# A change to a kernel

A Trainium2 kernel in Tile for eight cores. Each change is traced through the code before it is run; then its result is given, and at the end why.

## The inputs

From the reference program:

~~~python
D_MODEL = 1024
BATCH = 1
SEQ = 1024
DEPTH = 1
POOL_GROUPS = 4
POOL_WINDOWS = (2, 4, 8, 16)
POOL_GROUP_W = 128
POOL_W = POOL_GROUPS * POOL_GROUP_W
POOL_OUT_GROUP_W = D_MODEL // POOL_GROUPS
ATTN_HEADS = 16
HEAD_DIM = 64
ATTN_W = ATTN_HEADS * HEAD_DIM
Q_BLOCK = 128
N_BRANCH = 2
IN_W = POOL_W + 3 * ATTN_W + ATTN_HEADS + N_BRANCH * D_MODEL
PEER_HEADS = 8
N_KEYS = 128
N_EXPERTS = N_KEYS * N_KEYS
PEER_HALF = 128
PEER_KEY_DIM = 2 * PEER_HALF
PEER_TOPK = 16
TOK_CHUNK = 128
N_MOD = 6
EPS = 1e-6
NEG_INF = -1e30
kernel_name = "hybrid_pool_fox_peer_adaln_block"
_drawn_inputs = setup_float32
def setup_float32(seed: int = 0) -> dict:
    key = jax.random.key(0)
    ks = jax.random.split(key, 20)
    nrm = jax.random.normal
    d = D_MODEL
    x = nrm(ks[0], (BATCH, SEQ, d), jnp.float32)
    c = nrm(ks[1], (BATCH, d), jnp.float32)
    w_mod = nrm(ks[2], (DEPTH, d, N_MOD * d), jnp.float32) * (0.5 * d ** -0.5)
    b_mod = nrm(ks[3], (DEPTH, N_MOD * d), jnp.float32) * 0.02
    norm1_g = 1.0 + 0.02 * nrm(ks[4], (DEPTH, d), jnp.float32)
    w_in = nrm(ks[5], (DEPTH, d, IN_W), jnp.float32) * d ** -0.5
    b_f = jax.random.uniform(ks[6], (DEPTH, ATTN_HEADS), jnp.float32, 1.0, 4.0)
    w_pool = nrm(ks[7], (DEPTH, POOL_GROUPS, POOL_GROUP_W, POOL_OUT_GROUP_W), jnp.float32) * POOL_GROUP_W ** -0.5
    pool_scale = 1.0 + 0.02 * nrm(ks[8], (DEPTH, d), jnp.float32)
    w_out = nrm(ks[9], (DEPTH, d, d), jnp.float32) * d ** -0.5
    norm2_g = 1.0 + 0.02 * nrm(ks[10], (DEPTH, d), jnp.float32)
    peer_w_query = nrm(ks[11], (DEPTH, d, PEER_HEADS * PEER_KEY_DIM), jnp.float32) * d ** -0.5
    peer_sub_keys = nrm(ks[12], (DEPTH, PEER_HEADS, 2, N_KEYS, PEER_HALF), jnp.float32) * PEER_HALF ** -0.5
    peer_u = nrm(ks[13], (DEPTH, N_EXPERTS, d), jnp.float32) * d ** -0.5
    peer_v = nrm(ks[14], (DEPTH, N_EXPERTS, d), jnp.float32) * PEER_HEADS ** -0.5
    final_g = 1.0 + 0.02 * nrm(ks[15], (d,), jnp.float32)
    return {"x": x, "c": c, "w_mod": w_mod, "b_mod": b_mod, "norm1_g": norm1_g,
            "w_in": w_in, "b_f": b_f, "w_pool": w_pool, "pool_scale": pool_scale,
            "w_out": w_out, "norm2_g": norm2_g, "peer_w_query": peer_w_query,
            "peer_sub_keys": peer_sub_keys, "peer_u": peer_u, "peer_v": peer_v,
            "final_g": final_g}
def setup_float32(seed=0):
    import zlib
    import numpy as np
    out = dict(_drawn_inputs(seed))
    spreads = {}
    factors = {'norm1_g': 5.014, 'pool_scale': 19.243, 'norm2_g': 31.448, 'final_g': 7.76}
    for name, (base, spread) in spreads.items():
        noise = np.random.default_rng([zlib.crc32(name.encode()), seed]).standard_normal(out[name].shape)
        drawn = base * np.exp(spread * noise) if base else spread * noise
        out[name] = __import__('jax').numpy.asarray(drawn.astype(out[name].dtype))
    for name, factor in factors.items():
        out[name] = (out[name] * factor).astype(out[name].dtype)
    return out
def setup_inputs():
    return {k: jnp.asarray(v).astype(jnp.bfloat16) for k, v in setup_float32(0).items()}
~~~

## The kernel

This version passes the check below. Parts that the changes do not touch are left out, as marked.

~~~python
import numpy as np
import ml_dtypes
import concourse.bass as bass
from concourse import mybir
from concourse.kernels.custom_comms import mesh
ALL = ("core_a", "core_b", "hbm")
G = [list(range(8))]
F32 = mybir.dt.float32
BF = mybir.dt.bfloat16
U32 = mybir.dt.uint32
AF = mybir.ActivationFunctionType
OP = mybir.AluOpType
AX = mybir.AxisListType
# ... lines 14 to 21 stand in the diff
        "peer_u": (None, ALL, None),
        "peer_v": (None, ALL, None),
    }
def _tables():
    bf = ml_dtypes.bfloat16
    ident = np.eye(128, dtype=np.float32).astype(bf)
    tri = np.where(np.arange(128)[None, :] <= np.arange(128)[:, None], 0.0, -1e30).astype(bf)
    iota = np.broadcast_to(np.arange(128, dtype=np.float32), (128, 128)).astype(bf)
    ones = np.ones((128, 128), dtype=bf)
    triu = (np.arange(128)[:, None] <= np.arange(128)[None, :]).astype(np.float32).astype(bf)
    cst = np.concatenate([ident, tri, iota, ones, triu], axis=1)
# ... lines 33 to 44 left out
    return cst, fsel, band
def kernel(tc, ins, outs):
    nc = tc.nc
    V, S, P, T, SY = nc.vector, nc.scalar, nc.gpsimd, nc.tensor, nc.sync
    cst_np, fsel_np, band_np = _tables()
    cst_d = nc.inline_tensor(cst_np, name="cst_tab")
    fsel_d = nc.inline_tensor(fsel_np, name="fsel_tab")
    band_d = nc.inline_tensor(band_np, name="band_tab")
    with tc.sbuf_pool(name="arena", bufs=1) as pool, tc.psum_pool(name="ps", bufs=1) as psp:
        def at(off_k, shape, dt, name, bufs=1):
            return pool.tile(shape, dt, name=name, tag=name, offset=int(off_k * K), bufs=bufs)
        misc = [192 * K]
        def keep(shape, dt, name):
            n = int(np.prod(shape[1:])) * mybir.dt.size(dt)
            o = misc[0]
            misc[0] += (n + 31) // 32 * 32
            return pool.tile(shape, dt, name=name, tag=name, offset=o, bufs=1)
        def psa(shape, dt, name):
            return psp.tile(shape, dt, name=name, tag="a", bufs=4)
        def psb(shape, dt, name):
            return psp.tile(shape, dt, name=name, tag="b", bufs=2)
# ... lines 66 to 89 stand in the diff
        kz = [at(128.5, [128, 1024], BF, "kz0"), at(130.5, [128, 1024], BF, "kz1")]
# ... lines 91 to 206 stand in the diff
            t = psa([128, 512], F32, name)
            for k in range(8):
                T.matmul(t[:], lhsT=w[:, k, 0:128], rhs=hA[:, k, hf * 512:(hf + 1) * 512],
                         start=(k == 0), stop=(k == 7))
# ... lines 211 to 246 stand in the diff
                if i:
                    terms = [(0, i, 0), (1, i, 0), (0, i - 1, 1), (1, i - 1, 1)]
                else:
                    terms = [(0, 0, 2), (0, 0, 3), (1, 0, 2)]
                for n, (s_, ti, b) in enumerate(terms):
                    T.matmul(t[:, i % 4, :], lhsT=ut[:, s_, ti, :], rhs=band[:, b, :], start=(n == 0),
                             stop=(n == len(terms) - 1))
            (S.copy if hf else V.tensor_copy)(out=tk(pl, hf), in_=t[:].rearrange("p i t -> p (i t)"))
        fx = keep([128, 2, 8, 2], F32, "fx")
        fe = keep([128, 8, 2], F32, "fe")
# ... lines 257 to 264 stand in the diff
            for a in range(2):
                V.tensor_tensor_scan(out=fx[:, 1, :, a], data0=ones[:, 0:8], data1=fx[:, 0, :, a], initial=0.0,
                                     op0=OP.mult, op1=OP.add)
            V.tensor_tensor(out=fx[:, 1], in0=fx[:, 1], in1=fx[:, 0], op=OP.subtract)
            V.tensor_copy(out=fb[:, 0], in_=fx[:])
            V.tensor_tensor(out=fb[:, 1], in0=fx[:], in1=fb[:, 0], op=OP.subtract)
            for s_ in range(2):
                for a in range(2):
                    c0 = 64 * (1 - a)
                    for c1 in (c0, c0 + 32):
                        li = V.tensor_copy(out=lz[:, s_, :, :, c1], in_=fb[:, s_, :, :, a])
            return li
        def frows():
            fps = psb([128, 1024], F32, "fps")
            for i in range(8):
                for n, (s_, kd) in enumerate(((0, 0), (0, 1), (1, 0), (1, 1))):
                    T.matmul(fps[:, i * 128:(i + 1) * 128], lhsT=lz[:, s_, kd, i, :], rhs=(ones if kd else triu),
                             start=(n == 0), stop=(n == 3))
            fhi = at(172, [128, 1024], BF, "fhi")
            S.copy(out=fhi[:], in_=fps[:])
            V.scalar_tensor_tensor(out=kz[0][64:128], in0=fhi[64:128], scalar=fsel[64:128, 0:1], in1=fps[64:128],
# ... lines 286 to 294 stand in the diff
            T.matmul(t2[:], lhsT=wpool[:], rhs=pl[:, cs], start=True, stop=True)
# ... lines 296 to 315 stand in the diff
        sps_, st_, p_, ptp_, pt_ = {}, {}, {}, {}, {}
        def s_mm(n):
            i, a = units[n]
            L = (i + 1) * 128
            D = L - 128
            sps = sps_[n] = psb([128, 1024], F32, "sps")
            for o in range(0, D, 512):
                w = min(512, D - o)
                T.matmul(sps[:, o:o + w], lhsT=qz[a][:, D:L], rhs=kz[a][:, o:o + w], start=True, stop=True)
            T.matmul(sps[:, D:L], lhsT=qz[a][:, D:L], rhs=kz[a][:, D:L], start=True, stop=False)
            T.matmul(sps[:, D:L], lhsT=ident, rhs=tri, start=False, stop=True)
        def s_max(n):
            L = (units[n][0] + 1) * 128
            st = st_[n] = pool.tile([128, 4], F32, name="st", tag="st", offset=(174 * K), bufs=6)
            V.tensor_reduce(out=st[:, 0:1], in_=sps_[n][:, 0:L], axis=AX.X, op=OP.max, negate=True)
        def s_exp(n):
            L = (units[n][0] + 1) * 128
            p = p_[n] = at(162.25, [128, 1024], BF, "p", bufs=4)
            S.activation(out=p[:, 0:L], in_=sps_[n][:, 0:L], func=AF.Exp, bias=st_[n][:, 0:1],
                         accum_out=st_[n][:, 1:2])
        def s_norm(n):
            L = (units[n][0] + 1) * 128
            st, p = st_[n], p_[n]
            V.reciprocal(out=st[:, 2:3], in_=st[:, 1:2])
            P.tensor_scalar(out=p[:, 0:L], in0=p[:, 0:L], scalar1=st[:, 2:3], scalar2=0.5, op0=OP.mult, op1=OP.mult)
        def p_tr(n):
            i, a = units[n]
            ptp = psa([128, 8, 128], BF, "ptp")
            for j in range(i + 1):
                T.transpose(ptp[:, j, :], p_[n][:, j * 128:(j + 1) * 128], ident)
            pt = pt_[n] = at(154.25, [128, 8, 128], BF, "pt", bufs=3)
            (V.tensor_copy if a else S.copy)(out=pt[:, 0:i + 1, :], in_=ptp[:, 0:i + 1, :])
        def p_v(n):
            i, a = units[n]
            if a == 0:
                ybs[i] = psa([128, 128], F32, "ybp")
            for j in range(i + 1):
                T.matmul(ybs[i][:], lhsT=vz[a][:, j, :], rhs=pt_[n][:, j, :], start=(a == 0 and j == 0),
                         stop=(a == 1 and j == i))
        def y_out(i):
            cs = slice(i * 128, i * 128 + 128)
            yt = at(151.25, [128, 128], F32, "yt", bufs=2)
            V.scalar_tensor_tensor(out=yt[:], in0=tgb[:, cs], scalar=1.0, in1=ybs[i][:], op0=OP.add, op1=OP.mult)
            P.tensor_tensor(out=ysend[:, i, :], in0=yaG[:, cs], in1=yt[:], op=OP.add)
        gz = {}
        def gate_mm(nm, hf, k0):
            if k0 == 0:
                gz[nm] = psa([128, 512], F32, "z" + nm)
            for k in range(k0, k0 + 2):
# ... lines 365 to 371 stand in the diff
        gate("ga", 1)
        E = mybir.EngineType
        N = len(units)
        with tc.manual_schedule(engines={E.PE, E.Activation, E.DVE, E.Pool}):
            for n in range(N + 6):
                if n < N:
                    s_mm(n)
                    s_max(n)
                    s_exp(n)
                if 1 <= n <= N:
                    s_norm(n - 1)
                if n >= 6 and units[n - 6][1] == 1:
                    y_out(units[n - 6][0])
                if n >= 1 and work:
                    work.pop(0)()
                if 3 <= n < N + 3:
# ... lines 388 to 393 stand in the diff
        xtp = psa([128, 8, 128], BF, "xtp")
        for k in range(8):
            T.transpose(xtp[:, k, :], xt[:, k * 128:(k + 1) * 128], ident)
        S.copy(out=xT[:], in_=xtp[:])
        UT = at(0, [128, 16, 8, 128], BF, "UT")
        skT = at(60, [128, 16, 128], BF, "skT")
        for b in range(2):
            tp = psa([128, 8, 128], BF, "tp")
            for k in range(8):
                T.transpose(tp[:, k, :], skr[:, b * 8 + k, :], ident)
            nc.any.tensor_copy(out=skT[:, b * 8:b * 8 + 8, :], in_=tp[:])
        uev = []
        def utrans(j, eng, big=False):
            ur = urs[j] if j < 8 else at(144, [128, 1024], BF, "ur2", bufs=8)
            if j >= 8:
                SY.dma_start(out=ur[:], in_=ins["peer_u"][0, j * 128:(j + 1) * 128, :])
            tp = (psb if big else psa)([128, 8, 128], BF, "tp")
            for k in range(8):
                T.transpose(tp[:, k, :], ur[:, k * 128:(k + 1) * 128], ident)
            def ev(e):
                {"S": S.copy, "V": V.tensor_copy}[e](out=UT[:, j], in_=tp[:])
            if eng:
                ev(eng)
            else:
                uev.append(ev)
        for j in range(6):
            utrans(j, "SV"[j % 2])
        S.activation(out=warm[:], in_=ysend[:, 0, 0:1], func=AF.Sqrt, scale=0.0, bias=epsT[:])
        x1 = keep([128, 8, 128], F32, "x1")
        sq2 = at(112, [128, 8, 128], BF, "sqn2")
        xg = at(114, [128, 8, 128], F32, "xg")
        for m in range(8):
            t = psa([128, 128], F32, "prj")
            for r in range(8):
                T.matmul(t[:], lhsT=wout[:, r, m * 128:(m + 1) * 128],
                         rhs=yrecv[:, r, :], start=(r == 0), stop=(r == 7))
            V.scalar_tensor_tensor(out=x1[:, m, :], in0=t[:], scalar=gt1[:, m:m + 1], in1=xT[:, m, :],
                                   op0=OP.mult, op1=OP.add)
            S.activation(out=sq2[:, m, :], in_=x1[:, m, :], func=AF.Square)
            P.tensor_scalar(out=xg[:, m, :], in0=x1[:, m, :], scalar1=g2s[:, m:m + 1], scalar2=None, op0=OP.mult)
        ssp = psa([128, 128], F32, "n2ss")
        for k in range(8):
            T.matmul(ssp[:], lhsT=ones, rhs=sq2[:, k, :], start=(k == 0), stop=(k == 7))
        for j in range(6, 12):
            utrans(j, None, big=j in (6, 7))
        rr2 = keep([128, 128], F32, "rr2")
        S.activation(out=rr2[:], in_=ssp[:], func=AF.Sqrt, bias=epsT[:], scale=1.0 / 1024)
        V.reciprocal(out=rr2[:], in_=rr2[:])
        h2T = keep([128, 2, 8, 64], BF, "h2T")
        for kh in range(2):
            ks = slice(4 * kh, 4 * kh + 4)
            V.tensor_tensor(out=xg[:, ks, :], in0=xg[:, ks, :], in1=rr2[:].unsqueeze(1).broadcast_to([128, 4, 128]),
                            op=OP.mult)
        for k in range(8):
            o, i_ = h2T[:, :, k, :], xg[:, k, :].rearrange("p (h t) -> p h t", h=2)
            if k < 4:
                S.activation(out=o, in_=i_, func=AF.Identity, bias=sh2[:, k:k + 1])
            else:
                V.tensor_scalar(out=o, in0=i_, scalar1=sh2[:, k:k + 1], scalar2=None, op0=OP.add)
        for n, f in enumerate(uev):
            f("SV"[n % 2])
        hall = at(64, [128, 8, 2, 8, 64], BF, "hall")
        mesh.tile_mesh_allgather_device(tc, hall[:].rearrange("p r h k t -> p r (h k t)"),
                                        h2T[:].rearrange("p h k t -> p (h k t)"), "R p f -> S p R f",
                                        replica_groups=G)
        qpT = at(56, [128, 16, 128], BF, "qpT")
        sc = at(160, [128, 16, 128], F32, "sc")
        def qmm(b):
            t = psa([128, 4, 128], F32, "qp")
# ... lines 463 to 469 stand in the diff
            t = psa([128, 4, 128], F32, "scp")
            for m in range(4):
                hp = b * 4 + m
                T.matmul(t[:, m, :], lhsT=qpT[:, hp, :], rhs=skT[:, hp, :], start=True, stop=True)
            S.copy(out=sc[:, b * 4:b * 4 + 4, :], in_=t[:])
        for b in range(4):
            qmm(b)
            if b:
                smm(b - 1)
# ... lines 479 to 481 left out
        ic16 = keep([128, 16, 16], BF, "ic16")
        P.tensor_copy(out=ic16[:], in_=iota[:, 0:16].unsqueeze(2).broadcast_to([128, 16, 16]))
        io8 = at(176, [128, 128, 8], BF, "io8")
        P.tensor_copy(out=io8[:], in_=iota.unsqueeze(2).broadcast_to([128, 128, 8]))
        Vt = at(32, [128, 16, 1024], BF, "Vt")
        for q in range(4):
            SY.dma_start(out=Vt[:, q * 4:q * 4 + 4, :],
                         in_=ins["peer_v"][0, q * 512:(q + 1) * 512, :].rearrange("(j p) d -> p j d", p=128))
# ... lines 490 to 492 left out
        for hp in range(16):
            wk = at(168, [128, 128], F32, "wk", bufs=2)
            V.max(out=v16[:, hp, 0:8], in_=sc[:, hp, :])
            V.max_index(out=i16[:, hp, 0:8], in_max=v16[:, hp, 0:8], in_values=sc[:, hp, :])
            V.match_replace(out=wk[:], in_to_replace=v16[:, hp, 0:8], in_values=sc[:, hp, :], imm_value=NEG)
            V.max(out=v16[:, hp, 8:16], in_=wk[:])
            V.max_index(out=i16[:, hp, 8:16], in_max=v16[:, hp, 8:16], in_values=wk[:])
        ib = at(188, [128, 16, 16], BF, "ib")
        V.tensor_copy(out=ib[:], in_=i16[:])
        ibv = ib[:].rearrange("p (h s) r -> p h s r", s=2)
        ibx = []
        for s_ in range(2):
            t = at(80 + 4 * s_, [128, 8, 16, 16], BF, "ibx%d" % s_)
            S.copy(out=t[:], in_=ibv[:, :, s_, :].unsqueeze(3).broadcast_to([128, 8, 16, 16]))
            ibx.append(t)
# ... lines 508 to 510 left out
        V.tensor_tensor(out=cd[:, :, 0:64].rearrange("p h (a b) -> p h a b", a=8),
                        in0=s1[:, :, 0:8].unsqueeze(3).broadcast_to([128, 8, 8, 8]),
                        in1=s2[:, :, 0:8].unsqueeze(2).broadcast_to([128, 8, 8, 8]), op=OP.add)
        V.tensor_tensor(out=cd[:, :, 64:72], in0=s1[:, :, 0:1].broadcast_to([128, 8, 8]), in1=s2[:, :, 8:16], op=OP.add)
        V.tensor_tensor(out=cd[:, :, 72:80], in0=s2[:, :, 0:1].broadcast_to([128, 8, 8]), in1=s1[:, :, 8:16], op=OP.add)
        gv = at(191, [128, 8, 16], F32, "gv")
        gi = at(191.5, [128, 8, 16], U32, "gi")
        for h in range(8):
            wk = at(169, [128, 80], F32, "wk2", bufs=2)
# ... lines 520 to 525 left out
        V.tensor_tensor(out=gm[:], in0=gv[:], in1=gv[:, :, 0:1].broadcast_to([128, 8, 16]), op=OP.subtract)
        S.activation(out=gm[:], in_=gm[:], func=AF.Exp)
        gs = keep([128, 8], F32, "gs")
        V.tensor_reduce(out=gs[:], in_=gm[:], axis=AX.X, op=OP.add)
        V.reciprocal(out=gs[:], in_=gs[:])
        gb16 = at(166.5, [128, 128], BF, "gb16")
        V.tensor_tensor(out=gb16[:].rearrange("p (h k) -> p h k", h=8), in0=gm[:],
                        in1=gs[:].unsqueeze(2).broadcast_to([128, 8, 16]), op=OP.mult)
        gif = gi[:].rearrange("p h k -> p (h k)")
        aI = at(160.5, [128, 128], U32, "aI")
        V.tensor_single_scalar(out=aI[:], in_=gif, scalar=3, op=OP.logical_shift_right)
        bI = at(161, [128, 128], U32, "bI")
        V.tensor_single_scalar(out=bI[:], in_=gif, scalar=7, op=OP.bitwise_and)
        pos = at(161.5, [128, 128], F32, "pos")
        V.tensor_copy(out=pos[:], in_=gif)
        m0 = at(162, [128, 128], F32, "m0")
        V.tensor_scalar(out=m0[:], in0=pos[:], scalar1=64.0, scalar2=None, op0=OP.is_lt)
        m2 = at(162.5, [128, 128], F32, "m2")
        V.tensor_scalar(out=m2[:], in0=pos[:], scalar1=72.0, scalar2=None, op0=OP.is_ge)
        af = at(163, [128, 128], F32, "af")
        V.tensor_tensor(out=af[:], in0=aI[:], in1=m0[:], op=OP.mult)
        t1 = at(163.5, [128, 128], F32, "t1")
        V.scalar_tensor_tensor(out=t1[:], in0=pos[:], scalar=-64.0, in1=m2[:], op0=OP.add, op1=OP.mult)
        ab = at(164, [128, 128], BF, "ab")
        V.tensor_tensor(out=ab[:], in0=af[:], in1=t1[:], op=OP.add)
        bf_ = at(164.25, [128, 128], F32, "bf_")
        V.tensor_tensor(out=bf_[:], in0=bI[:], in1=m0[:], op=OP.mult)
        V.tensor_tensor(out=m0[:], in0=m0[:], in1=m2[:], op=OP.add)
        V.tensor_scalar(out=m0[:], in0=m0[:], scalar1=-1.0, scalar2=1.0, op0=OP.mult, op1=OP.add)
        V.scalar_tensor_tensor(out=t1[:], in0=pos[:], scalar=-56.0, in1=m0[:], op0=OP.add, op1=OP.mult)
        bb = at(164.75, [128, 128], BF, "bb")
        V.tensor_tensor(out=bb[:], in0=bf_[:], in1=t1[:], op=OP.add)
        rank = []
        for s_, rk in ((0, ab), (1, bb)):
            eq = at(168 + 4 * s_, [128, 8, 16, 16], BF, "eq%d" % s_)
            V.tensor_tensor(out=eq[:],
                            in0=rk[:].rearrange("p (h k) -> p h k", h=8).unsqueeze(2).broadcast_to([128, 8, 16, 16]),
                            in1=ic16[:].unsqueeze(1).broadcast_to([128, 8, 16, 16]), op=OP.is_equal)
            V.tensor_tensor(out=eq[:], in0=eq[:], in1=ibx[s_][:], op=OP.mult)
            for w in (8, 4, 2):
                V.tensor_tensor(out=eq[:, :, 0:w, :], in0=eq[:, :, 0:w, :], in1=eq[:, :, w:2 * w, :], op=OP.add)
            iib = at(166 + 0.25 * s_, [128, 8, 16], BF, "iib%d" % s_)
            V.tensor_tensor(out=iib[:], in0=eq[:, :, 0, :], in1=eq[:, :, 1, :], op=OP.add)
            rank.append(iib)
        trp = psa([128, 3, 128], BF, "trp")
        T.transpose(trp[:, 0, :], rank[0][:].rearrange("p h k -> p (h k)"), ident)
        T.transpose(trp[:, 1, :], rank[1][:].rearrange("p h k -> p (h k)"), ident)
        T.transpose(trp[:, 2, :], gb16[:], ident)
        prT = keep([128, 3, 128], BF, "prT")
        V.tensor_copy(out=prT[:], in_=trp[:])
        wrecv = []
        for hf in range(2):
            ws = at(144 + 16 * hf, [128, 128, 64], BF, "ws%d" % hf)
            for t8 in range(8):
                tk0 = hf * 64 + t8 * 8
                def bc(n):
                    return prT[:, n, tk0:tk0 + 8].unsqueeze(1).broadcast_to([128, 128, 8])
                o2 = at(178, [128, 128, 8], BF, "o2", bufs=2)
                o1 = at(182, [128, 128, 8], BF, "o1", bufs=2)
                V.tensor_tensor(out=o2[:], in0=io8[:], in1=bc(1), op=OP.is_equal)
                V.tensor_tensor(out=o1[:], in0=io8[:], in1=bc(0), op=OP.is_equal)
                V.tensor_tensor(out=o1[:], in0=o1[:], in1=bc(2), op=OP.mult)
                for q2 in range(2):
                    wp = psa([128, 4, 128], F32, "wp")
                    for q in range(4):
                        T.matmul(wp[:, q, :], lhsT=o2[:, :, q2 * 4 + q], rhs=o1[:, :, q2 * 4 + q], start=True, stop=True)
                    dst = ws[:, :, t8 * 8 + q2 * 4:t8 * 8 + q2 * 4 + 4].rearrange("p i t -> p t i")
                    S.copy(out=dst, in_=wp[:])
            wr = at(80 + 16 * hf, [128, 8, 16, 64], BF, "wr%d" % hf)
            mesh.tile_mesh_alltoall_device(tc, wr[:].rearrange("p r j t -> p r (j t)"),
                                           ws[:].rearrange("p (s j) t -> p s (j t)", s=8), replica_groups=G)
            wrecv.append(wr)
        act = at(112, [128, 16, 2, 8, 64], BF, "act")
        for hf in range(2):
            for j in range(16):
                t = psb([128, 8, 64], F32, "g1")
                for k in range(8):
                    T.matmul(t[:], lhsT=UT[:, j, k, :], rhs=hall[:, :, hf, k, :],
                             start=(k == 0), stop=(k == 7))
                S.activation(out=act[:, j, hf], in_=t[:], func=AF.Gelu)
        fg = vecs[:, 16:24]
        def bk(ap, n):
            return ap.unsqueeze(2).broadcast_to([128, 8, n])
        for hf in range(2):
            for j in range(16):
                V.tensor_tensor(out=act[:, j, hf], in0=act[:, j, hf], in1=wrecv[hf][:, :, j, :], op=OP.mult)
        pieces = [(0, 0, 64), (1, 0, 32), (1, 32, 16), (1, 48, 16)]
        def gemm2(pi, hooks={}):
            hf, o, n = pieces[pi]
            rs = at((176, 184, 188, 190)[pi], [128, 8, 8, n], BF, "rs%d" % pi)
            for m in range(8):
                if m in hooks:
                    hooks[m]()
                t = psa([128, 8, n], F32, "g2")
                for j in range(16):
                    T.matmul(t[:], lhsT=Vt[:, j, m * 128:(m + 1) * 128], rhs=act[:, j, hf, :, o:o + n],
                             start=(j == 0), stop=(j == 15))
                S.copy(out=rs[:, :, m, :], in_=t[:])
            ro = at((160, 168, 172, 174)[pi], [128, 8, 8, n], BF, "ro%d" % pi)
            mesh.tile_mesh_alltoall_device(tc, ro[:].rearrange("p r m t -> p r (m t)"),
                                           rs[:].rearrange("p s m t -> p s (m t)"), replica_groups=G)
            return ro
        def final(pi, ro):
# ... lines 629 to 637 left out
            def f0():
                if pi < len(pieces) - 1:
                    V.tensor_reduce(out=x2[:], in_=ro[:].rearrange("p r m t -> p m t r"), axis=AX.X, op=OP.add)
# ... lines 641 to 666 left out
        S.activation(out=warm[:], in_=act[:, 15, 1, 7, 63:64], func=AF.Sqrt, scale=0.0, bias=epsT[:])
# ... lines 668 to 676 left out
~~~

## The check

Each version is built for the chip and then run in the instruction-level simulator with its race detector on. The run must end, and the outputs must be finite and agree with the reference within bounds. A version can fail by a data race, a semaphore race, a deadlock, NaN or inf, wrong values, a read of memory that it has not written, or a refusal by the build. The simulator fills memory that was never written with NaN and refuses most reads of bytes that still belong to an earlier tile. Tile gives a tile its slot at its first write; tiles of one tag take their slots in the order in which the code first writes them, while other ready work may be reordered; a deadlock over slots is found when the kernel is built. The race detector takes semaphore waits and drains, with what follows from them, as order. Queue order serves between TensorE's matmuls and transposes, except in the row-tile case below; on another engine it does not order a compute instruction's write after an earlier compute instruction's read, whatever the distance. It also counts as data races, when nothing orders them, two engines on one PSUM bank and 32-partition quadrant, reads included; two matmuls from different row tiles of one tiling mode into one bank and quadrant; and two Pool instructions in which different Q7 cores both read or both write the same 16 partitions, the cores being counted from each operand's start partition. A wait on an engine's compute instruction covers its earlier compute instructions. Most reads of SBUF or PSUM bytes last written under another tensor's name are refused, padding included.

## Change 1, to the kernel above

~~~diff
--- before.py
+++ after.py
@@ -14,8 +14,8 @@
 K = 1024
 def input_shard_spec():
     return {
-        "w_mod": (None, None, ALL),
-        "b_mod": (None, ALL),
+        "w_mod": (None, ALL, None),
+        "c": (None, ALL),
         "b_f": (None, ALL),
         "w_pool": (None, ("core_a", "core_b"), None, "hbm"),
         "pool_scale": (None, ALL),
@@ -66,24 +66,38 @@
         pid = nc.partition_id()
         epsT = keep([128, 1], F32, "epsT")
         V.memset(epsT[:], 1e-6)
-        cT = keep([128, 8], BF, "cT")
+        cT = keep([128, 1], BF, "cT")
         SY.dma_start(out=cT[:], in_=ins["c"][0, :].rearrange("(p k) -> p k", p=128))
-        wm = at(48, [128, 8, 768], BF, "wm")
-        wmsrc = ins["w_mod"][0].rearrange("(p k) e -> p k e", p=128)
-        for f in range(3):
-            SY.dma_start(out=wm[:, :, f * 256:(f + 1) * 256], in_=wmsrc[:, :, f * 256:(f + 1) * 256])
         cst = keep([128, 640], BF, "cst")
-        S.dma_start(out=cst[:], in_=cst_d[:, :])
         ident, tri, iota = cst[:, 0:128], cst[:, 128:256], cst[:, 256:384]
         ones, triu = cst[:, 384:512], cst[:, 512:640]
-        vraw = at(62, [31, 128], BF, "vraw")
-        for o, nm, n in ((0, "norm1_g", 8), (8, "norm2_g", 8), (24, "pool_scale", 1), (25, "b_mod", 6)):
+        SY.dma_start(out=ident, in_=cst_d[:, 0:128])
+        wm = at(48, [128, 2048], BF, "wm")
+        wm2 = at(20, [128, 4096], BF, "wm2")
+        SY.dma_start(out=wm[:], in_=ins["w_mod"][0, :, 0:2048])
+        wi = ins["w_in"][0].rearrange("(k p) e -> p k e", p=128)
+        wz, wn = {}, {}
+        wn["v"] = at(112, [128, 8, 130], BF, "wnv")
+        wz["v"] = at(99.75, [128, 8, 130], BF, "wzv")
+        for n, nm in enumerate(("q", "k", "u", "ga", "gb")):
+            wn[nm] = at(114.25 + 2 * n, [128, 8, 128], BF, "wn" + nm)
+            wz[nm] = at(102 + 2 * n, [128, 8, 128], BF, "wz" + nm)
+        xa = at(0, [128, 8, 1024], BF, "xa")
+        xsrc = ins["x"][0].rearrange("(i p) d -> p i d", p=128)
+        def xload(*ii):
+            for i in ii:
+                SY.dma_start(out=xa[:, i, :], in_=xsrc[:, i, :])
+        xload(0, 1)
+        SY.dma_start(out=wn["v"][:, :, 0:128], in_=wi[:, :, bass.ds(pid * 128 + 2560, 128)])
+        SY.dma_start(out=wn["v"][:, :, 128:130], in_=wi[:, :, bass.ds(pid * 2 + 3584, 2)])
+        xload(2, 3)
+        vraw = at(62, [73, 128], BF, "vraw")
+        for o, nm, n in ((0, "norm1_g", 8), (8, "norm2_g", 8), (24, "pool_scale", 1), (25, "b_mod", 48)):
             S.dma_start(out=vraw[o:o + n, :], in_=ins[nm][0].rearrange("(k p) -> k p", p=128))
         S.dma_start(out=vraw[16:24, :], in_=ins["final_g"].rearrange("(k p) -> k p", p=128))
-        xa = at(0, [128, 8, 1024], BF, "xa")
-        xsrc = ins["x"][0].rearrange("(i p) d -> p i d", p=128)
-        for i in range(8):
-            SY.dma_start(out=xa[:, i, :], in_=xsrc[:, i, :])
+        S.dma_start(out=cst[:, 128:640], in_=cst_d[:, 128:640])
+        bfT = keep([128, 2], BF, "bfT")
+        S.dma_start(out=bfT[:], in_=ins["b_f"][0:1, :].broadcast_to([128, 2]))
         warm = keep([128, 1], F32, "warm")
         S.activation(out=warm[:], in_=epsT[:], func=AF.Sqrt)
         qz = [at(124.5, [128, 1024], BF, "qz0"), at(126.5, [128, 1024], BF, "qz1")]
@@ -91,116 +105,146 @@
         vz = [at(132.5, [128, 8, 128], BF, "vz0"), at(134.5, [128, 8, 128], BF, "vz1")]
         lz = at(162.25, [128, 2, 2, 8, 128], BF, "lz")
         ut = at(136.5, [128, 2, 8, 128], BF, "ut")
-        P.memset(lz[:], 0.0)
+        wzero = at(188, [128, 512], BF, "wzero")
+        V.memset(wzero[:], 0.0)
+        wps = psb([128, 512], F32, "wps")
+        for _ in range(8):
+            T.matmul(wps[:], lhsT=wzero[:, 0:128], rhs=wzero[:], start=True, stop=True)
         P.memset(vz[0][:, :, 64:128], 0.0)
         P.memset(vz[1][:, :, 0:64], 0.0)
-        mps = psa([128, 8], F32, "mps")
-        for f in range(6):
-            for k in range(8):
-                T.matmul(mps[:, f:f + 1], lhsT=wm[:, k, f * 128:(f + 1) * 128], rhs=cT[:, k:k + 1],
-                         start=(k == 0), stop=(k == 7))
-        wps = psb([128, 512], F32, "wps")
-        for _ in range(8):
-            T.matmul(wps[:], lhsT=ident, rhs=wm[:, 7, 256:768], start=True, stop=True)
-        vps = psa([128, 32], BF, "vps")
-        T.transpose(vps[:, 0:31], vraw[:], ident[0:31, 0:31])
-        vecs = keep([128, 31], F32, "vecs")
-        V.tensor_copy(out=vecs[:], in_=vps[:, 0:31])
-        msend = keep([128, 6], F32, "msend")
-        msi = V.tensor_tensor(out=msend[:], in0=mps[:, 0:6], in1=vecs[:, 25:31], op=OP.add)
+        P.memset(qz[0][64:128], 0.0)
+        P.memset(qz[1][0:64], 0.0)
+        def modpart(w, n, nm):
+            mps = psa([128, n], F32, "mps" + nm)
+            for e in range(n):
+                T.matmul(mps[:, e:e + 1], lhsT=w[:, e * 128:(e + 1) * 128], rhs=cT[:], start=True, stop=True)
+            msend = keep([128, n], F32, "msend" + nm)
+            msi = V.tensor_copy(out=msend[:], in_=mps[:])
+            every = at(145 + int(nm), [128, 8, n], F32, "mev" + nm)
+            mesh.tile_mesh_allgather_device(tc, every[:], msend[:], "R p f -> S p R f", replica_groups=G)
+            return msi, every
         mod = keep([128, 48], F32, "mod")
-        mesh.tile_mesh_allgather_device(tc, mod[:].rearrange("p (r f) -> p r f", r=8), msend[:],
-                                        "R p f -> S p R f", replica_groups=G)
+        vecs = keep([128, 73], F32, "vecs")
+        def modsum(every, e0, n):
+            m = mod[:, e0:e0 + n]
+            V.tensor_reduce(out=m, in_=every[:].rearrange("p r f -> p f r"), axis=AX.X, op=OP.add)
+            V.tensor_tensor(out=m, in0=m, in1=vecs[:, 25 + e0:25 + e0 + n], op=OP.add)
+        msi, every1 = modpart(wm, 16, "1")
         sh1, sc1, gt1 = mod[:, 0:8], mod[:, 8:16], mod[:, 16:24]
         sh2, sc2, gt2 = mod[:, 24:32], mod[:, 32:40], mod[:, 40:48]
-        wi = ins["w_in"][0].rearrange("(k p) e -> p k e", p=128)
-        wz = {}
-        wz["v"] = at(112, [128, 8, 130], BF, "wzv")
-        for n, nm in enumerate(("q", "k", "u", "ga", "gb")):
-            wz[nm] = at(114.25 + 2 * n, [128, 8, 128], BF, "wz" + nm)
         fsel = keep([128, 1], F32, "fsel")
         band = at(145, [128, 4, 128], BF, "band")
-        bfT = keep([128, 2], BF, "bfT")
         wpool = keep([128, 128], BF, "wpool")
         xt = at(60, [128, 1024], BF, "xt")
         skr = at(56, [128, 16, 128], BF, "skr")
-        wout = at(176, [128, 8, 1024], BF, "wout")
-        wq = at(80, [128, 8, 2048], BF, "wq")
         urs = [pool.tile([128, 1024], BF, name="ur", tag="ur", offset=64 * K, bufs=8) for j in range(8)]
-        ss = keep([128, 8], F32, "ss")
-        rs_ = keep([128, 8], F32, "rs_")
-        dg = at(16, [128, 8, 2, 128], BF, "dg")
-        hA = at(32, [128, 8, 1024], BF, "hA")
-        def xnorm(hf, dve):
-            for i in range(4 * hf, 4 * hf + 4):
-                jk = at(20, [128, 1024], BF, "jk", bufs=2)
-                if i % 4 in dve:
-                    V.scalar_tensor_tensor(out=jk[:], in0=xa[:, i, :], scalar=1.0, in1=xa[:, i, :], op0=OP.mult,
-                                           op1=OP.mult, accum_out=ss[:, i:i + 1])
-                else:
-                    S.activation(out=jk[:], in_=xa[:, i, :], func=AF.Square, accum_out=ss[:, i:i + 1])
-                r1 = rs_[:, i:i + 1]
-                gi_ = S.activation(out=r1, in_=ss[:, i:i + 1], func=AF.Sqrt, bias=epsT[:], scale=1.0 / 1024)
-                V.reciprocal(out=r1, in_=r1)
-                V.tensor_scalar(out=dg[:, i, 0, :], in0=ident, scalar1=r1, scalar2=None, op0=OP.mult)
-                V.scalar_tensor_tensor(out=dg[:, i, 1, :], in0=ident, scalar=r1, in1=dg[:, i, 0, :], op0=OP.mult,
-                                       op1=OP.subtract)
-            return gi_
-        def xtrans(hf):
-            def ev(src, k):
-                o = hA[:, k, hf * 512:(hf + 1) * 512]
-                if k % 2:
-                    return S.activation(out=o, in_=src, func=AF.Identity, scale=g1s[:, k:k + 1], bias=sh1[:, k:k + 1])
-                else:
-                    return V.tensor_scalar(out=o, in0=src, scalar1=g1s[:, k:k + 1], scalar2=sh1[:, k:k + 1],
-                                           op0=OP.mult, op1=OP.add)
-            bk_ = []
-            for k in range(4):
-                bk_.append(psa([128, 512], F32, "xps")[:])
-            for _ in range(2):
-                t = psb([128, 1024], F32, "xps2")
-                bk_ += [t[:, 0:512], t[:, 512:1024]]
-            for i in range(4):
-                for k in range(8):
-                    for s_ in range(2):
-                        T.matmul(bk_[k][:, i * 128:(i + 1) * 128], lhsT=xa[:, 4 * hf + i, k * 128:(k + 1) * 128],
-                                 rhs=dg[:, 4 * hf + i, s_, :], start=(s_ == 0), stop=(s_ == 1))
-            return lambda: [ev(b, k) for k, b in enumerate(bk_)][-2:]
-        gate_i = xnorm(0, (2,))
-        with tc.issue_after(gate_i.ins):
-            SY.dma_start(out=wz["v"][:, :, 0:128], in_=wi[:, :, bass.ds(pid * 128 + 2560, 128)])
-            SY.dma_start(out=wz["v"][:, :, 128:130], in_=wi[:, :, bass.ds(pid * 2 + 3584, 2)])
-            for nm, base in (("q", 512), ("k", 1536)):
-                SY.dma_start(out=wz[nm][:], in_=wi[:, :, bass.ds(pid * 128 + base, 128)])
-            SY.dma_start(out=wz["u"][:], in_=wi[:, :, bass.ds((pid // 2) * 128, 128)])
+        def wload(nm, base):
+            SY.dma_start(out=wn[nm][:], in_=wi[:, :, bass.ds(base, 128)])
+        with tc.issue_after(msi.ins):
+            wload("q", pid * 128 + 512)
+            wload("k", pid * 128 + 1536)
+            xload(4, 5, 6, 7)
+            wload("u", (pid // 2) * 128)
+            SY.dma_start(out=wm2[:], in_=ins["w_mod"][0, :, 2048:6144])
             SY.dma_start(out=fsel[:], in_=fsel_d[:, :])
             SY.dma_start(out=band[:], in_=band_d[bass.ds(pid, 1), :, :, :].rearrange("o p n f -> (o p) n f"))
-            SY.dma_start(out=bfT[:], in_=ins["b_f"][0:1, :].broadcast_to([128, 2]))
-            for nm, base in (("ga", 3600), ("gb", 4624)):
-                SY.dma_start(out=wz[nm][:], in_=wi[:, :, bass.ds(pid * 128 + base, 128)])
+            wload("ga", pid * 128 + 3600)
+            wload("gb", pid * 128 + 4624)
             SY.dma_start(out=wpool[:], in_=ins["w_pool"][0, 0])
             SY.dma_start(out=xt[:], in_=ins["x"][0, bass.ds(pid * 128, 128), :])
             SY.dma_start(out=skr[:], in_=ins["peer_sub_keys"][0].rearrange("h s n c -> n (h s) c"))
             for j in range(8):
                 SY.dma_start(out=urs[j][:], in_=ins["peer_u"][0, j * 128:(j + 1) * 128, :])
-            SY.dma_start(out=wout[:], in_=ins["w_out"][0].rearrange("(k p) e -> p k e", p=128))
-            for c4 in range(4):
-                SY.dma_start(out=wq[:, 2 * c4:2 * c4 + 2, :],
-                             in_=ins["peer_w_query"][0, c4 * 256:(c4 + 1) * 256, :].rearrange("(k p) e -> p k e", p=128))
-        ev0 = xtrans(0)
-        P.memset(qz[0][64:128], 0.0)
-        P.memset(qz[1][0:64], 0.0)
+        ss = keep([128, 8], F32, "ss")
+        rs_ = keep([128, 8], F32, "rs_")
+        rsb = keep([128, 2, 8], BF, "rsb")
+        rB = at(28, [128, 1024], F32, "rB")
+        hA = at(32, [128, 8, 1024], BF, "hA")
+        def xtr(i, e):
+            t = psa([128, 8, 128], BF, "xps")
+            for k in range(8):
+                T.transpose(t[:, k, :], xa[:, i, k * 128:(k + 1) * 128], ident)
+            (S.copy if e == "S" else V.tensor_copy)(out=hA[:, :, i * 128:(i + 1) * 128], in_=t[:])
+        def jkt():
+            return at(184, [128, 1024], BF, "jk", bufs=2)
+        def gram(i):
+            t = psa([128, 128], F32, "gram")
+            for k in range(8):
+                h = hA[:, k, i * 128:(i + 1) * 128]
+                T.matmul(t[:], lhsT=h, rhs=h, start=(k == 0), stop=(k == 7))
+            V.scalar_tensor_tensor(out=jkt()[:, 0:128], in0=t[:], scalar=1.0, in1=ident, op0=OP.mult, op1=OP.mult,
+                                   accum_out=ss[:, i:i + 1])
+        def square(i, e):
+            if e == "S":
+                S.activation(out=jkt()[:], in_=xa[:, i, :], func=AF.Square, accum_out=ss[:, i:i + 1])
+            else:
+                V.scalar_tensor_tensor(out=jkt()[:], in0=xa[:, i, :], scalar=1.0, in1=xa[:, i, :], op0=OP.mult,
+                                       op1=OP.mult, accum_out=ss[:, i:i + 1])
+        def rstd(hf):
+            hs = slice(4 * hf, 4 * hf + 4)
+            S.activation(out=rs_[:, hs], in_=ss[:, hs], func=AF.Sqrt, bias=epsT[:], scale=1.0 / 1024)
+            V.reciprocal(out=rs_[:, hs], in_=rs_[:, hs])
+            V.tensor_copy(out=rsb[:, 0, hs], in_=rs_[:, hs])
+            V.tensor_tensor(out=rsb[:, 1, hs], in0=rs_[:, hs], in1=rsb[:, 0, hs], op=OP.subtract)
+        def rbc(hf):
+            t = psa([128, 512], F32, "rbp")
+            for i in range(4):
+                for s_ in range(2):
+                    T.matmul(t[:, i * 128:(i + 1) * 128],
+                             lhsT=rsb[:, s_, 4 * hf + i:4 * hf + i + 1].broadcast_to([128, 128]), rhs=ident,
+                             start=(s_ == 0), stop=(s_ == 1))
+            S.copy(out=rB[:, hf * 512:(hf + 1) * 512], in_=t[:])
+        for i in range(4):
+            xtr(i, "SV"[i % 2])
+            if i:
+                gram(i - 1)
+        vps = psa([128, 74], BF, "vps")
+        T.transpose(vps[:, 0:73], vraw[:], ident[0:73, 0:73])
+        V.tensor_copy(out=vecs[:], in_=vps[:, 0:73])
+        gram(3)
+        rstd(0)
+        modsum(every1, 0, 16)
+        g1s = keep([128, 8], F32, "g1s")
+        V.scalar_tensor_tensor(out=g1s[:], in0=sc1, scalar=1.0, in1=vecs[:, 0:8], op0=OP.add, op1=OP.mult)
+        sh1b = keep([128, 2, 8], BF, "sh1b")
+        V.tensor_copy(out=sh1b[:, 0], in_=sh1)
+        V.tensor_tensor(out=sh1b[:, 1], in0=sh1, in1=sh1b[:, 0], op=OP.subtract)
+        def wscale(nm, eng, k0=0, k1=8):
+            n = wn[nm].shape[2]
+            eng.tensor_tensor(out=wz[nm][:, k0:k1], in0=wn[nm][:, k0:k1],
+                              in1=g1s[:, k0:k1].unsqueeze(2).broadcast_to([128, k1 - k0, n]), op=OP.mult)
+        for k in range(8):
+            if k % 2:
+                S.activation(out=wz["v"][:, k], in_=wn["v"][:, k], func=AF.Copy, scale=g1s[:, k:k + 1])
+            else:
+                V.tensor_scalar(out=wz["v"][:, k], in0=wn["v"][:, k], scalar1=g1s[:, k:k + 1], scalar2=None, op0=OP.mult)
+        wscale("q", P)
+        wscale("k", V)
+        wscale("u", P)
+        wscale("ga", P)
+        wscale("gb", P)
         P.memset(qz[0][64:65], 1.0)
         P.memset(qz[0][96:97], 1.0)
         P.memset(qz[1][0:1], 1.0)
         P.memset(qz[1][32:33], 1.0)
-        g1s = keep([128, 8], F32, "g1s")
-        V.scalar_tensor_tensor(out=g1s[:], in0=sc1, scalar=1.0, in1=vecs[:, 0:8], op0=OP.add, op1=OP.mult)
-        e6, e7 = ev0()
-        with tc.issue_after(e6.ins), tc.issue_after(e7.ins):
-            xnorm(1, (1, 3))
-        g2s = keep([128, 8], F32, "g2s")
-        V.scalar_tensor_tensor(out=g2s[:], in0=sc2, scalar=1.0, in1=vecs[:, 8:16], op0=OP.add, op1=OP.mult)
+        P.memset(lz[:], 0.0)
+        vB = keep([128, 130], F32, "vB")
+        bqp = keep([128, 3], F32, "bqp")
+        def vbias():
+            t = psa([128, 130], F32, "vbp")
+            for k in range(8):
+                for s_ in range(2):
+                    T.matmul(t[:], lhsT=sh1b[:, s_, k:k + 1].broadcast_to([128, 128]), rhs=wn["v"][:, k, :],
+                             start=(k == 0 and s_ == 0), stop=(k == 7 and s_ == 1))
+            V.tensor_copy(out=vB[:], in_=t[:])
+            V.tensor_tensor(out=vB[:, 128:130], in0=vB[:, 128:130], in1=bfT[:], op=OP.add)
+        def cbias(n, nm, c):
+            t = psa([128, 1], F32, "cbp")
+            for k in range(8):
+                for s_ in range(2):
+                    T.matmul(t[:], lhsT=wn[nm][:, k, :], rhs=sh1b[:, s_, k:k + 1],
+                             start=(k == 0 and s_ == 0), stop=(k == 7 and s_ == 1))
+            V.tensor_scalar(out=bqp[:, n:n + 1], in0=t[:], scalar1=c, scalar2=None, op0=OP.mult)
         ps05 = keep([128, 1], F32, "ps05")
         V.tensor_scalar(out=ps05[:], in0=vecs[:, 24:25], scalar1=0.5, scalar2=None, op0=OP.mult)
         def zmm(w, hf, name):
@@ -211,36 +255,43 @@
             return t
         def tk(ap, hf):
             return ap[:, hf * 512:(hf + 1) * 512]
-        zf = keep([128, 8, 2], F32, "zf")
         pl = at(48, [128, 1024], BF, "pl")
         yaG = at(52, [128, 1024], F32, "yaG")
         tgb = at(149.25, [128, 1024], BF, "tgb")
+        zvt = at(176, [128, 8, 130], F32, "zvt")
         def zv(i0, n):
             t = psa([128, 3, 130], F32, "zv")
             for i in range(n):
                 for k in range(8):
                     T.matmul(t[:, i, :], lhsT=hA[:, k, (i0 + i) * 128:(i0 + i + 1) * 128], rhs=wz["v"][:, k, :],
                              start=(k == 0), stop=(k == 7))
-            V.tensor_tensor(out=zf[:, i0:i0 + n, :], in0=t[:, 0:n, 128:130],
-                            in1=bfT[:].unsqueeze(1).broadcast_to([128, n, 2]), op=OP.add)
-            V.tensor_copy(out=vz[0][:, i0:i0 + n, 0:64], in_=t[:, 0:n, 0:64])
-            S.copy(out=vz[1][:, i0:i0 + n, 64:128], in_=t[:, 0:n, 64:128])
+            for i in range(n):
+                V.scalar_tensor_tensor(out=zvt[:, i0 + i, :], in0=t[:, i, :], scalar=rs_[:, i0 + i:i0 + i + 1], in1=vB[:],
+                                       op0=OP.mult, op1=OP.add)
+        def vcopy(hf):
+            hs = slice(4 * hf, 4 * hf + 4)
+            for a in range(2):
+                P.tensor_copy(out=vz[a][:, hs, 64 * a:64 * a + 64], in_=zvt[:, hs, 64 * a:64 * a + 64])
         def zu(hf):
             t = psa([128, 4, 128], F32, "zu")
             for i in range(4):
                 for k in range(8):
                     T.matmul(t[:, i, :], lhsT=hA[:, k, (4 * hf + i) * 128:(4 * hf + i + 1) * 128], rhs=wz["u"][:, k, :],
                              start=(k == 0), stop=(k == 7))
-            S.copy(out=ut[:, 0, 4 * hf:4 * hf + 4, :], in_=t[:])
-            V.tensor_tensor(out=ut[:, 1, 4 * hf:4 * hf + 4, :], in0=t[:], in1=ut[:, 0, 4 * hf:4 * hf + 4, :],
-                            op=OP.subtract)
+            for i in range(4):
+                j = 4 * hf + i
+                S.activation(out=ut[:, 0, j, :], in_=t[:, i, :], func=AF.Copy, scale=rs_[:, j:j + 1])
+                V.scalar_tensor_tensor(out=ut[:, 1, j, :], in0=t[:, i, :], scalar=rs_[:, j:j + 1], in1=ut[:, 0, j, :],
+                                       op0=OP.mult, op1=OP.subtract)
         def zqk(hf):
             t = zmm(wz["q"], hf, "zq")
-            S.activation(out=tk(qz[0][0:64], hf), in_=t[0:64], func=AF.Copy, scale=0.125)
-            S.activation(out=tk(qz[1][64:128], hf), in_=t[64:128], func=AF.Copy, scale=0.125)
+            z = at(16, [128, 512], F32, "zt", bufs=2)
+            V.scalar_tensor_tensor(out=z[:], in0=t[:], scalar=0.125, in1=tk(rB, hf), op0=OP.mult, op1=OP.mult)
+            P.tensor_scalar(out=tk(qz[0][0:64], hf), in0=z[0:64], scalar1=bqp[0:64, 0:1], scalar2=None, op0=OP.add)
+            P.tensor_scalar(out=tk(qz[1][64:128], hf), in0=z[64:128], scalar1=bqp[64:128, 0:1], scalar2=None, op0=OP.add)
             t = zmm(wz["k"], hf, "zk")
-            V.tensor_copy(out=tk(kz[0][0:64], hf), in_=t[0:64])
-            S.copy(out=tk(kz[1][64:128], hf), in_=t[64:128])
+            V.tensor_tensor(out=tk(kz[0][0:64], hf), in0=t[0:64], in1=tk(rB[0:64], hf), op=OP.mult)
+            V.tensor_tensor(out=tk(kz[1][64:128], hf), in0=t[64:128], in1=tk(rB[64:128], hf), op=OP.mult)
         def pooling(hf):
             t = psa([128, 4, 128], F32, "pool")
             for i in range(4 * hf, 4 * hf + 4):
@@ -257,8 +308,9 @@
         zm = keep([128, 8, 2], F32, "zm")
         fb = keep([128, 2, 2, 8, 2], BF, "fb")
         def forget():
-            V.tensor_scalar(out=zm[:], in0=zf[:], scalar1=0.0, scalar2=None, op0=OP.min)
-            V.scalar_tensor_tensor(out=fe[:], in0=zm[:], scalar=2.0, in1=zf[:], op0=OP.mult, op1=OP.subtract)
+            zf = zvt[:, :, 128:130]
+            V.tensor_scalar(out=zm[:], in0=zf, scalar1=0.0, scalar2=None, op0=OP.min)
+            V.scalar_tensor_tensor(out=fe[:], in0=zm[:], scalar=2.0, in1=zf, op0=OP.mult, op1=OP.subtract)
             S.activation(out=fe[:], in_=fe[:], func=AF.Exp)
             S.activation(out=fe[:], in_=fe[:], func=AF.Ln, bias=1.0)
             V.tensor_tensor(out=fx[:, 0], in0=fe[:], in1=zm[:], op=OP.subtract)
@@ -286,9 +338,14 @@
                                    op0=OP.mult, op1=OP.add)
             V.scalar_tensor_tensor(out=kz[1][0:64], in0=fhi[0:64], scalar=fsel[0:64, 0:1], in1=fps[0:64],
                                    op0=OP.mult, op1=OP.add)
+        def gate_out(n, hf, t):
+            z = at(16, [128, 512], F32, "zt", bufs=2)
+            V.tensor_tensor(out=z[:], in0=t[:], in1=tk(rB, hf), op=OP.mult)
+            c = 1 if n == "ga" else 2
+            S.activation(out=tk((yaG if n == "ga" else tgb)[:], hf), in_=z[:], func=AF.Tanh, scale=0.5,
+                         bias=bqp[:, c:c + 1])
         def gate(n, hf):
-            t = zmm(wz[n], hf, "z" + n)
-            S.activation(out=tk((yaG if n == "ga" else tgb)[:], hf), in_=t[:], func=AF.Tanh, scale=0.5)
+            gate_out(n, hf, zmm(wz[n], hf, "z" + n))
         def yap(hf):
             cs = slice(hf * 512, (hf + 1) * 512)
             t2 = psa([128, 512], F32, "yap")
@@ -296,20 +353,44 @@
             t2s = at(141 + 2 * hf, [128, 512], F32, "t2s%d" % hf)
             S.activation(out=t2s[:], in_=t2[:], func=AF.Copy, scale=ps05[:])
             V.scalar_tensor_tensor(out=yaG[:, cs], in0=yaG[:, cs], scalar=1.0, in1=t2s[:], op0=OP.add, op1=OP.mult)
+        vbias()
+        cbias(0, "q", 0.125)
         zv(0, 3)
         zv(3, 1)
+        vcopy(0)
+        rbc(0)
         zqk(0)
-        xtrans(1)()
+        for i in range(4, 8):
+            square(i, "SSVS"[i % 4])
+            xtr(i, "VSVV"[i % 4])
+        rstd(1)
         zv(4, 3)
         zv(7, 1)
+        vcopy(1)
+        rbc(1)
         S.activation(out=warm[:], in_=hA[:, 7, 1023:1024], func=AF.Exp, scale=0.0)
         forget()
         zqk(1)
+        cbias(1, "ga", 0.5)
+        cbias(2, "gb", 0.5)
+        _, every2 = modpart(wm2, 32, "2")
+        modsum(every2, 16, 32)
+        g2s = keep([128, 8], F32, "g2s")
+        V.scalar_tensor_tensor(out=g2s[:], in0=sc2, scalar=1.0, in1=vecs[:, 8:16], op0=OP.add, op1=OP.mult)
         zu(0)
         zu(1)
         frows()
         pooling(0)
         pooling(1)
+        wout = at(176, [128, 8, 1024], BF, "wout")
+        SY.dma_start(out=wout[:], in_=ins["w_out"][0].rearrange("(k p) e -> p k e", p=128))
+        wqs = []
+        def wqload(c4):
+            wqs.append(at(80 + 8 * c4, [128, 2, 2048], BF, "wq%d" % c4))
+            SY.dma_start(out=wqs[c4][:],
+                         in_=ins["peer_w_query"][0, c4 * 256:(c4 + 1) * 256, :].rearrange("(k p) e -> p k e", p=128))
+        for c4 in range(3):
+            wqload(c4)
         ysend = at(50, [128, 8, 128], BF, "ysend")
         units = [(i, a) for i in range(7, -1, -1) for a in range(2)]
         pend, ybs = [], {}
@@ -365,7 +446,7 @@
                 T.matmul(gz[nm][:], lhsT=wz[nm][:, k, 0:128], rhs=hA[:, k, hf * 512:(hf + 1) * 512], start=(k == 0),
                          stop=(k == 7))
             if k0 == 6:
-                S.activation(out=tk((yaG if nm == "ga" else tgb)[:], hf), in_=gz[nm][:], func=AF.Tanh, scale=0.5)
+                gate_out(nm, hf, gz[nm])
         work = [lambda k0=k0: gate_mm("gb", 1, k0) for k0 in range(0, 8, 2)] + [lambda: yap(1)]
         work += [lambda nm=nm, k0=k0: gate_mm(nm, 0, k0) for nm in ("ga", "gb") for k0 in range(0, 8, 2)]
         work.append(lambda: yap(0))
@@ -388,6 +469,7 @@
                     p_tr(n - 3)
                 if 5 <= n < N + 5:
                     p_v(n - 5)
+        wqload(3)
         yrecv = keep([128, 8, 128], BF, "yrecv")
         mesh.tile_mesh_alltoall_device(tc, yrecv[:], ysend[:], replica_groups=G)
         xT = keep([128, 8, 128], BF, "xT")
@@ -463,7 +545,7 @@
             for m in range(4):
                 hp = b * 4 + m
                 for k in range(8):
-                    T.matmul(t[:, m, :], lhsT=wq[:, k, hp * 128:(hp + 1) * 128], rhs=h2T[:, :, k, :],
+                    T.matmul(t[:, m, :], lhsT=wqs[k // 2][:, k % 2, hp * 128:(hp + 1) * 128], rhs=h2T[:, :, k, :],
                              start=(k == 0), stop=(k == 7))
             S.copy(out=qpT[:, b * 4:b * 4 + 4, :], in_=t[:])
         def smm(b):
~~~

### Trace

**Step 1, the hunks.**
- Shard spec: `w_mod` is split on its input rows and `c` likewise; `b_mod` becomes whole.
- Setup: `cT` is [128,1], `wm`/`wm2` replace the old `wm`, `wn` holds raw weights and `wz` scaled ones, and `vraw` has 73 rows.
- Modulation: `modpart`/`modsum` gather per-core partial sums (8 ranks × 16, then × 32) and add them.
- Norm: `xtr` transposes raw x into `hA`; `gram`/`square` give `ss`; `rstd` and `rbc` build `rs_` and `rB`. The `dg` matmuls go.
- Projections: `zv`, `zu`, `zqk` and the gates apply rstd after the matmul; `vbias` and `cbias` add the shift.
- `wout` and the four `wqs` tiles are allocated and loaded later; `qmm` indexes `wqs`.

**Step 2, shards and modulation.** Is the contraction split the same way on both operands? Core r holds `w_mod` rows 128r..128r+127 and the same slice of `c`. `"(p k) -> p k"` with p=128 gives k=1, so partition p matches. Column e=0 takes `w[:, 0:128]`, e=7 takes 896:1024, e=15 takes 1920:2048; `wm2` starts at 2048, which is e=16. `mod[:, e]` on partition p is output e·128+p, as the old `(r f)` = 6r+f gave. The bias is `vecs[:, 25 + e0:...]`: columns 25..40, then 41..72, and 25+48=73 fits. The reduction runs over r through `"p r f -> p f r"`, in fp32. The values are right.

**Step 3, is every row of `vraw` written?** Rows 0-7, 8-15, 16-23, 24 and 25-72 come from five DMAs, so all 73 are. The 2-byte transpose has an odd count of 73, which by the Trainium skill's PSUM page zeroes the half-word after it. `vps` is 74 wide, so that lands in its own padding column, and only 0:73 is read.

**Step 4, SBUF map in KiB.** `xa` 0-16, `zt` 16-20, `wm2` 20-28, `rB` 28-32, `hA` 32-48, `wm` 48-52, `yaG` 52-56, `skr` 56-60, `xt` 60-62, `vraw` 62-62.25, `ur` 64-80. `wzv` is 99.75-101.78, the other `wz` 102-112, `wnv` 112-114.03, the other `wn` 114.25-124.25. `band` is 145-146, `mev1` 146-146.5, `mev2` 147-148, `tgb` from 149.25. `zvt` is 176-180.06, `jk` 184-188, `wzero` 188-189. These early tiles are disjoint.

**Step 5, reused bytes.** `pl` and `ysend` lie on `wm`, whose matmuls are traced long before. `wout` 176-192 lies on `zvt`, `jk` and `wzero`; it is traced after `vcopy(1)` and `forget`, the last readers. `wqs[2]` 96-104 covers `wzv` and `wz["q"]`, last read by `zv(7, 1)` and `zqk(1)`, both earlier. `wqs[3]` 104-112 covers k, u and both gate weights; `wqload(3)` stands after the scheduled loop, where the gate matmuls end. No slot wait points forward, so no cycle appears here.

**Step 6, the keep region above 192 KiB, in bytes.** Up to `ps05`: eps and cT 64, cst 1280, bfT 32, warm 32, mod 192, vecs 320, msends 64+128, fsel 32, wpool 256, ss/rs_/rsb/g1s/sh1b 160, vB 544, bqp 32, g2s 32, ps05 32: 3200. Then fx, fe, zm, fb 384; yrecv and xT 4096; x1 4096; rr2 512; h2T 2048; ic16 512; gs 32; prT 768. The sum is 15648. The passing version had 14720 on the same lines. Usable space is about 208 KiB, so about 16,200 here, leaving about 550. Left-out lines may hold more `keep` calls; the printed ones fit, but the margin is thin.

**Step 7, statistics.** `gram(i)` forms XᵀX for one token block; masking with `ident` and accumulating leaves each token's sum of squares in fp32 `ss`. i=0..3 use this, i=4..7 `square`. `rs_[:, i]` is per token. In `rbc`, `lhsT` is a step-0 broadcast column and `rhs=ident`, so out[m,n]=rs[n], hi plus lo. Each 128-column group closes before the next `start`, so clearing the bank's bits harms nothing.

**Step 8, the algebra.** h·W = rstd·(x·(g1s∘W)) + sh1·W. `zv` adds `vB`, which holds sh1·W plus `bfT`. q: `0.125` times `rB`, then `bqp` 0 scaled by 0.125. Gates: tanh(0.5·t·rB + 0.5·bias), with `cbias(1, "ga", 0.5)`. Does k lack its shift wrongly? q·bk is constant over the keys of one query, so softmax removes it. Does u? `zu` also has no shift. That is exact only if the band weights of each output token sum to zero (window mean minus the token). The band table is in left-out lines 33 to 44, so this stays open; the separate hi/lo bands 2 and 3 for block 0 fit either form.

**Step 9, operands and engines.** Pool reads and writes only SBUF, `zvt`, `z`, `wn`, `bqp` among others. In `zqk`, both Pool halves start at cores 0-3, on partitions 0-63 and 64-127 of different bytes, so no shared 16 partitions. `memset(qz[0][96:97])` after `memset(qz[0][64:128])` does use different cores on partition 96; Tile tracks that WAW and generates the semaphores, and several Pool instructions now sit between them. DVE takes one PSUM input per instruction, and in `zqk` the `kz[1]` write uses partitions 64:128 throughout.

**Step 10, PSUM.** In `zu`, ACT and DVE both read `t`. The four ACT columns and four DVE columns share one bank and all quadrants; Tile serialises same-bank pairs of two engines within a tensor, so they are ordered. `zv` 3·130·4 = 1560 bytes fits a bank. `vbias` opens one group at k=0, s=0 and closes at k=7, s=1.

**Step 11, the scheduled loop.** `gate_mm` still takes one `a` slot per gate; `gate_out` frees it after a DVE read. `zt` has two slots; the third z waits on the first tanh, which is earlier in ACT's order. gb 1, `yap(1)`, ga 0, gb 0, `yap(0)` keep producer before consumer. `bqp` 1 and 2 are written before `gate("ga", 1)`.

**Step 12, `qmm`.** k=0 reads `wqs[0][:, 0]`, k=3 `wqs[1][:, 1]`, k=7 `wqs[3][:, 1]`; rows c4·256+128·(k%2)+p equal 128k+p. Correct.

**Step 13, weighing.** No printed line leads to a failure. Two things remain open: unseen `keep` calls against about 550 bytes (a build refusal), and the u shift (wrong values). The riskiest new access is the `wout` load over `zvt`; its being traced after `forget()` and `vcopy(1)` closes it, since Tile then orders the slot. The forecast is a pass.

Verdict before the run: it passes the check (chance of passing: 73 in 100).

### Result

The version passed the check.

## Why change 1 passed

A near version deadlocked:

~~~text
concourse.bass_interp.DeadlockException: Deadlock detected!
Tile vbp_374 (needed by I-375, InstMatmult from kernel.py::243) is waiting for a slot of tag 'a' of pool 'ps' (bufs=4); all of that tag's slots are held by gram_266, gram_287, gram_308, gram_322.
Tile jk_275 (needed by I-276, InstTensorScalarPtr from kernel.py::181) is waiting for a slot of tag 'jk' (without tag= or offset=, a tile's tag is its name) of pool 'arena' (bufs=2); live tiles on the bytes of that tag's free slots: wout_203.
[cut]
~~~

From that version to this one:

~~~diff
--- before.py
+++ after.py
@@ -138,6 +138,4 @@
         xt = at(60, [128, 1024], BF, "xt")
         skr = at(56, [128, 16, 128], BF, "skr")
-        wout = at(176, [128, 8, 1024], BF, "wout")
-        wq = at(80, [128, 8, 2048], BF, "wq")
         urs = [pool.tile([128, 1024], BF, name="ur", tag="ur", offset=64 * K, bufs=8) for j in range(8)]
         def wload(nm, base):
@@ -158,8 +156,4 @@
             for j in range(8):
                 SY.dma_start(out=urs[j][:], in_=ins["peer_u"][0, j * 128:(j + 1) * 128, :])
-            SY.dma_start(out=wout[:], in_=ins["w_out"][0].rearrange("(k p) e -> p k e", p=128))
-            for c4 in range(4):
-                SY.dma_start(out=wq[:, 2 * c4:2 * c4 + 2, :],
-                             in_=ins["peer_w_query"][0, c4 * 256:(c4 + 1) * 256, :].rearrange("(k p) e -> p k e", p=128))
         ss = keep([128, 8], F32, "ss")
         rs_ = keep([128, 8], F32, "rs_")
@@ -389,4 +383,13 @@
         pooling(0)
         pooling(1)
+        wout = at(176, [128, 8, 1024], BF, "wout")
+        SY.dma_start(out=wout[:], in_=ins["w_out"][0].rearrange("(k p) e -> p k e", p=128))
+        wqs = []
+        def wqload(c4):
+            wqs.append(at(80 + 8 * c4, [128, 2, 2048], BF, "wq%d" % c4))
+            SY.dma_start(out=wqs[c4][:],
+                         in_=ins["peer_w_query"][0, c4 * 256:(c4 + 1) * 256, :].rearrange("(k p) e -> p k e", p=128))
+        for c4 in range(3):
+            wqload(c4)
         ysend = at(50, [128, 8, 128], BF, "ysend")
         units = [(i, a) for i in range(7, -1, -1) for a in range(2)]
@@ -467,4 +470,5 @@
                 if 5 <= n < N + 5:
                     p_v(n - 5)
+        wqload(3)
         yrecv = keep([128, 8, 128], BF, "yrecv")
         mesh.tile_mesh_alltoall_device(tc, yrecv[:], ysend[:], replica_groups=G)
@@ -542,5 +546,5 @@
                 hp = b * 4 + m
                 for k in range(8):
-                    T.matmul(t[:, m, :], lhsT=wq[:, k, hp * 128:(hp + 1) * 128], rhs=h2T[:, :, k, :],
+                    T.matmul(t[:, m, :], lhsT=wqs[k // 2][:, k % 2, hp * 128:(hp + 1) * 128], rhs=h2T[:, :, k, :],
                              start=(k == 0), stop=(k == 7))
             S.copy(out=qpT[:, b * 4:b * 4 + 4, :], in_=t[:])
~~~

The change puts many tiles on reused bytes, and the place where the near version deadlocked is 176 to 192 KiB. `wout = at(176, [128, 8, 1024], BF, "wout")` covers `zvt` (176), `jk` (184) and `wzero` (188). A tile takes its slot at its first write, and `wout`'s first write is its load. In the passing version that load stands after `pooling(1)`, so every `jkt()`, `zv`, `vcopy` and `forget()` comes before it in the code, and the load only waits for tiles whose last uses are already traced.

In the near version the load stood in the early run of loads, ahead of the first `jkt()` in `gram`. The message says `jk_275` waits because "live tiles on the bytes of that tag's free slots: wout_203". `wout` stays live until the projection matmuls, which depend on the norm that needs `jk`. The four `gram` tiles then hold all slots of tag `a`, because the `scalar_tensor_tensor` that reads them writes `jk`; so `vbp_374` waits too.

The old `wq` at 80 likewise covered `wzv` and the other `wz` tiles (99.75 to 112). Splitting it lets `wqload(3)`, on 104 to 112, wait until after the gate matmuls in the scheduled loop. The message, as far as it is shown, does not name that pair.

On a chip. No chip run of this version is shown, and a pass in the simulator leaves that open.

The trace in hindsight. The forecast was right. Step 5 decided it: it placed `wout` on `zvt`, `jk` and `wzero` and closed it by the load's later position; step 13 repeats this, naming only `zvt`. Step 6's sums hold on recounting: the items up to `ps05` add to 3200, all the printed `keep` calls to 15648, and those of the earlier version to 14720. Steps 6 and 8 rested on left-out lines: unseen `keep` calls and the band table. The pass settles both for this check: the build found space, and u without its shift agrees with the reference within the bounds.

To carry over. When a change makes tiles share bytes by fixed offsets, check that each later tile's first write, a load included, stands in the code after the first write of every tile it covers, and that no use it waits for depends on it or on work queued behind it, above all when that later tile's own readers depend on those tiles.
